# A change to a kernel

A Trainium2 kernel in Tile for eight cores. Each change is traced through the code before it is run; then its result is given, and at the end why.

## The inputs

From the reference program:

~~~python
D_MODEL = 1024
BATCH = 1
SEQ = 512
DEPTH = 2
CTX_LEN = 256
GRID_W = 64
HEAD_DIM = 64
A_Q_HEADS = 6
A_KV_HEADS = 2
F_GROUPS = 4
F_GROUP_CH = 64
C_Q_HEADS = 6
C_KV_HEADS = 2
WINDOW = 128
Q_BLOCK = 128
ROPE_THETA = 10000.0
AXIS_ROT = HEAD_DIM // 2
D_FF = -(-8 * D_MODEL // (3 * 256)) * 256
NORM_EPS = 1e-6
NEG_INF = -1e30
Q_A_W = A_Q_HEADS * HEAD_DIM
KV_A_W = A_KV_HEADS * HEAD_DIM
F_W = F_GROUPS * F_GROUP_CH
Q_C_W = C_Q_HEADS * HEAD_DIM
KV_C_W = C_KV_HEADS * HEAD_DIM
IN_WIDTH = Q_A_W + 2 * KV_A_W + F_W + Q_C_W + 2 * KV_C_W
MIX_WIDTH = Q_A_W + F_W + Q_C_W
kernel_name = 'hybrid_dit_global_fourier_window_heads'
_drawn_inputs = setup_float32
def setup_float32(seed: int = 0) -> dict:
    key = jax.random.key(0)
    ks = jax.random.split(key, 18)
    n = jax.random.normal
    f32 = jnp.float32
    return {
        'x': n(ks[0], (BATCH, SEQ, D_MODEL), f32),
        'c': n(ks[1], (BATCH, D_MODEL), f32),
        'ctx': n(ks[2], (BATCH, CTX_LEN, D_MODEL), f32),
        'c_ctx': n(ks[3], (D_MODEL,), f32),
        'w_ada': 0.02 * n(ks[4], (DEPTH, D_MODEL, 6 * D_MODEL), f32),
        'b_ada': 0.01 * n(ks[5], (DEPTH, 6 * D_MODEL), f32),
        'g_mix': 1.0 + 0.05 * n(ks[6], (DEPTH, D_MODEL), f32),
        'g_ffn': 1.0 + 0.05 * n(ks[7], (DEPTH, D_MODEL), f32),
        'w_in': n(ks[8], (DEPTH, D_MODEL, IN_WIDTH), f32) * D_MODEL ** -0.5,
        'q_norm': 1.0 + 0.05 * n(ks[9], (DEPTH, HEAD_DIM), f32),
        'k_norm': 1.0 + 0.05 * n(ks[10], (DEPTH, HEAD_DIM), f32),
        'sink': 0.5 * n(ks[11], (DEPTH, C_Q_HEADS), f32),
        'w_out': n(ks[12], (DEPTH, MIX_WIDTH, D_MODEL), f32) * MIX_WIDTH ** -0.5,
        'w_gate': n(ks[13], (DEPTH, D_MODEL, D_FF), f32) * D_MODEL ** -0.5,
        'w_up': n(ks[14], (DEPTH, D_MODEL, D_FF), f32) * D_MODEL ** -0.5,
        'w_down': n(ks[15], (DEPTH, D_FF, D_MODEL), f32) * D_FF ** -0.5,
        'g_final': 1.0 + 0.05 * n(ks[16], (D_MODEL,), f32),
    }
def setup_float32(seed=0):
    import zlib
    import numpy as np
    out = dict(_drawn_inputs(seed))
    spreads = {}
    factors = {'b_ada': 3.653, 'g_mix': 4.863, 'q_norm': 8.0, 'k_norm': 8.0, 'sink': 8.0}
    for name, (base, spread) in spreads.items():
        noise = np.random.default_rng([zlib.crc32(name.encode()), seed]).standard_normal(out[name].shape)
        drawn = base * np.exp(spread * noise) if base else spread * noise
        out[name] = __import__('jax').numpy.asarray(drawn.astype(out[name].dtype))
    for name, factor in factors.items():
        out[name] = (out[name] * factor).astype(out[name].dtype)
    return out
def setup_inputs():
    return {k: jnp.asarray(v).astype(jnp.bfloat16) for k, v in setup_float32(0).items()}
~~~

## The kernel

This version passes the check below.

~~~python
import numpy as np
import ml_dtypes
import concourse.bass as bass
import concourse.tile as tile
from concourse import mybir
from concourse.kernels.custom_comms import mesh
BF = mybir.dt.bfloat16
HF = mybir.dt.float16
F32 = mybir.dt.float32
ACT = mybir.ActivationFunctionType
OP = mybir.AluOpType
AX = mybir.AxisListType
G8 = [list(range(8))]
AX8 = ("core_a", "core_b", "hbm")
EPS = 1e-6
BIG = 1e30
def input_shard_spec():
    return {
        "w_ada": (None, AX8, None),
        "c": (None, AX8),
        "c_ctx": (AX8,),
        "w_gate": (None, None, AX8),
        "w_up": (None, None, AX8),
        "w_down": (None, AX8, None),
    }
def make_tables():
    t = {}
    inv = 10000.0 ** (-np.arange(0, 32, 2, dtype=np.float64) / 32)
    tok = np.arange(512)
    ang = np.concatenate([(tok // 64)[:, None] * inv, (tok % 64)[:, None] * inv], axis=-1)
    cs, sn = np.cos(ang), np.sin(ang)
    full = np.concatenate([cs, cs, -sn, sn], axis=-1).astype(np.float32)
    perm = tok.reshape(2, 2, 128).transpose(1, 0, 2).reshape(-1)
    t["rope"] = full.reshape(2, 2, 128, 128)
    t["ropek"] = full[perm].reshape(4, 128, 128)
    qmask = np.zeros((2, 2, 128, 2, 512), np.float32)
    kmask = np.zeros((2, 2, 128, 2, 4, 128), np.float32)
    for hf in range(2):
        qpos = 256 * hf + np.arange(256)
        ok = np.abs(qpos[:, None] - perm[None, :]) <= 128
        m = np.where(ok, 0.0, -BIG)
        qmask[1, hf] = m.reshape(2, 128, 512).transpose(1, 0, 2)
        kmask[1, hf] = m.reshape(2, 128, 4, 128).transpose(3, 0, 2, 1)
    t["qmask"] = qmask.reshape(4, 128, 1024).astype(ml_dtypes.bfloat16)
    t["kmask"] = kmask.reshape(4, 128, 1024).astype(ml_dtypes.bfloat16)
    flags = np.zeros((8, 128, 8), np.float32)
    for r in range(8):
        fa = 1.0 if r % 4 < 2 else 0.0
        flags[r, :, 0] = fa * 0.125
        flags[r, :, 1] = (1 - fa) * 0.125
        flags[r, :, 2] = fa
        flags[r, :, 3] = 1 - fa
        flags[r, :, 4] = -0.5 * fa
        flags[r, :, 5] = -BIG * fa
    t["flags"] = flags
    t["eye3"] = np.broadcast_to(np.eye(3, dtype=np.float32).reshape(1, 9), (128, 9)).copy()
    ch = np.arange(64)
    csc = np.zeros((8, 64, 64), np.float64)
    for r in range(8):
        n = (r % 2) * 32 + np.arange(32)
        a = 2 * np.pi * np.outer(ch, n) / 64
        csc[r, :, :32] = np.cos(a) / 8
        csc[r, :, 32:] = np.sin(a) / 8
    t["csc"] = csc.astype(np.float16)
    a = 2 * np.pi * ((perm[:, None] * perm[None, :]) % 512) / 512
    d = np.stack([np.cos(a), -np.sin(a)], axis=1) / np.sqrt(512.0)
    t["dftx"] = d.reshape(4, 128, 1024).astype(np.float16)
    o = np.arange(256)
    a = 2 * np.pi * ((o[:, None] * o[None, :]) % 256) / 256
    d = np.stack([np.cos(a), -np.sin(a)], axis=1) / 16.0
    t["dftc"] = d.reshape(2, 128, 512).astype(np.float16)
    t["ident"] = np.eye(128).astype(ml_dtypes.bfloat16)
    return t
def kernel(tc, ins, outs):
    nc = tc.nc
    V, S, P, T = nc.vector, nc.scalar, nc.gpsimd, nc.tensor
    tabs = {k: nc.inline_tensor(v, name="tab_" + k) for k, v in make_tables().items()}
    out = outs[0]
    S.preload_act_table_set("natural_log_exp_and_others")
    sy = nc.sync
    pid = sy.partition_id()
    hf = sy.snap(pid // 4)
    tt_ = sy.snap((pid // 2) % 2)
    gg = sy.snap(pid % 2)
    colq = sy.snap(tt_ * 896 + gg * 192)
    colk = sy.snap(tt_ * 896 + gg * 64 + 384)
    colf = sy.snap((pid // 2) * 64 + 640)
    mvar = sy.snap(tt_ * 2 + hf)
    hfv = V.snap(V.partition_id() // 4)
    import contextlib
    es = contextlib.ExitStack()
    with es:
        cst = es.enter_context(tc.sbuf_pool(name="cst", bufs=1))
        wrk = es.enter_context(tc.sbuf_pool(name="wrk", bufs=2))
        ps2 = es.enter_context(tc.psum_pool(name="ps2", bufs=2))
        ps1 = es.enter_context(tc.psum_pool(name="ps1", bufs=4))
        def two(dt=F32):
            return ps2.tile([128, 1024 if dt == F32 else 2048], dt, name="two", tag="two")
        def one(dt=F32):
            return ps1.tile([128, 512 if dt == F32 else 1024], dt, name="one", tag="one")
        turn = [0]
        def stream():
            turn[0] += 1
            return f"s{turn[0] % 4}"
        def bc(ap, axis, n):
            a = ap.unsqueeze(axis)
            shp = list(a.shape)
            shp[axis] = n
            return a.to_broadcast(shp)
        def big(shape, dt, name, tag=None):
            return cst.tile(shape, dt, name=name, tag=tag or name)
        ET = mybir.EngineType
        es.enter_context(tc.manual_schedule(engines={ET.PE, ET.DVE, ET.Activation, ET.SP}))
        cT = big([128, 2], BF, "cT")
        sy.dma_start(out=cT[:, 0:1], in_=ins["c"][0:1, :].rearrange("o p -> p o"))
        sy.dma_start(out=cT[:, 1:2], in_=ins["c_ctx"][:].unsqueeze(1))
        wada = [[big([128, 1024], BF, f"wada{i}{j}", f"wa{i}{j}") for j in range(2)] for i in range(6)]
        def load_wada(i):
            for j in range(2):
                o = (i % 3) * 2048 + j * 1024
                sy.dma_start(out=wada[i][j][:], in_=ins["w_ada"][i // 3, :, o : o + 1024])
        load_wada(0)
        xown = big([128, 1024], BF, "xown")
        xr = ins["x"][0].rearrange("(a q) d -> a q d", a=4)
        cr = ins["ctx"][0].rearrange("(h q) d -> h q d", h=2)
        for h in range(2):
            sy.dma_start(out=xown[64 + h * 16 : 80 + h * 16, :], in_=cr[h, bass.ds(pid * 16, 16), :])
        pidp = P.snap(P.partition_id() * 16)
        for i in range(4):
            P.dma_start(out=xown[i * 16 : i * 16 + 16, :], in_=xr[(i % 2) * 2 + i // 2, bass.ds(pidp, 16), :])
        ident = big([128, 128], BF, "ident")
        S.dma_start(out=ident[:], in_=tabs["ident"][:, :])
        rows = big([128, 2, 128], BF, "rows")
        gqk = big([128, 2, 2, 64], BF, "gqk")
        P.dma_start(out=gqk[:, 0], in_=ins["q_norm"][:, :].unsqueeze(0).to_broadcast([128, 2, 64]))
        P.dma_start(out=gqk[:, 1], in_=ins["k_norm"][:, :].unsqueeze(0).to_broadcast([128, 2, 64]))
        eye3 = big([128, 3, 3], F32, "eye3")
        P.dma_start(out=eye3[:].rearrange("p a b -> p (a b)"), in_=tabs["eye3"][:, :])
        gatet = big([1, 16], HF, "gatet")
        def sp_gate(ap):
            sy.dma_start(out=gatet[:], in_=ap)
        win, wf, wz = {}, {}, {}
        def load_win(l):
            win[l] = big([128, 8, 320], BF, f"win{l}", "win")
            wi = ins["w_in"][l].rearrange("(k p) f -> p k f", p=128)
            sy.dma_start(out=win[l][:, :, 192:256], in_=wi[:, :, bass.ds(colk, 64)])
            sy.dma_start(out=win[l][:, :, 256:320], in_=wi[:, :, bass.ds(colk + 128, 64)])
        def load_winq(l):
            wi = ins["w_in"][l].rearrange("(k p) f -> p k f", p=128)
            sy.dma_start(out=win[l][:, :, 0:192], in_=wi[:, :, bass.ds(colq, 192)])
        def load_wf(l):
            wf[l] = big([128, 8, 64], BF, f"wf{l}", "wf")
            wi = ins["w_in"][l].rearrange("(k p) f -> p k f", p=128)
            sy.dma_start(out=wf[l][:], in_=wi[:, :, bass.ds(colf, 64)])
        wout = {}
        def alloc_wout(l):
            wout[l] = big([128, 8, 1024], BF, f"wout{l}")
        def load_wout(l, i):
            k0, n, r0 = ((0, 3, 0), (3, 3, 640), (6, 2, 384))[i]
            sy.dma_start(out=wout[l][:, k0 : k0 + n, :], in_=ins["w_out"][l][r0 : r0 + 128 * n, :].rearrange("(k p) f -> p k f", p=128))
        wg, wu, wd = {}, {}, {}
        def alloc_ffn(l):
            wgu = big([128, 2, 8, 352], BF, f"wgu{l}")
            wg[l], wu[l] = wgu[:, 0], wgu[:, 1]
            wd[l] = big([128, 3, 1024], BF, f"wd{l}")
        def load_gu(l, i):
            sy.dma_start(out=(wg, wu)[i][l], in_=ins[("w_gate", "w_up")[i]][l].rearrange("(k p) f -> p k f", p=128))
        def load_wd(l):
            sy.dma_start(out=wd[l][:, 0:2, :], in_=ins["w_down"][l, 0:256, :].rearrange("(k p) f -> p k f", p=128))
            sy.dma_start(out=wd[l][0:96, 2, :], in_=ins["w_down"][l, 256:352, :])
        load_wf(0)
        load_win(0)
        ones = big([128, 128], HF, "ones")
        V.memset(ones[:], 1.0)
        epst = big([128, 1], F32, "epst")
        V.memset(epst[:], EPS)
        onet = big([128, 1], F32, "onet")
        V.memset(onet[:], 1.0)
        yk = big([128, 6, 128], HF, "yk")
        P.memset(yk[:, :, 64:67], -1.0)
        yq = big([128, 2, 3, 128], HF, "yq")
        P.memset(yq[:, :, :, 64:67], 0.0)
        vv = big([128, 6, 65], HF, "vv")
        P.memset(vv[:, :, 64:65], 1.0)
        def sigmoid(sg, src, hc):
            n = src.shape[0]
            V.tensor_scalar(hc, src, -80.0, None, op0=OP.max)
            S.activation(sg, hc, ACT.Exp, scale=-1.0)
            S.activation(sg, sg, ACT.Ln, bias=onet[0:n])
            S.activation(sg, sg, ACT.Exp, scale=-1.0)
        silf = big([128, 2], F32, "silf")
        chc = big([128, 2], F32, "chc")
        sigmoid(silf[:], cT[:], chc[:])
        V.tensor_tensor(silf[:], silf[:], chc[:], op=OP.mult)
        sil = big([128, 4], HF, "sil")
        V.tensor_copy(sil[:, 0:2], silf[:])
        V.tensor_tensor(sil[:, 2:4], silf[:], sil[:, 0:2], op=OP.subtract)
        identh = big([128, 128], HF, "identh")
        V.tensor_copy(identh[:], ident[:])
        S.dma_start(out=rows[0:96, 0, :], in_=ins["b_ada"][:, :].rearrange("l (m p) -> (l m) p", p=128))
        S.dma_start(out=rows[0:16, 1, :], in_=ins["g_mix"][:, :].rearrange("l (m p) -> (l m) p", p=128))
        S.dma_start(out=rows[16:32, 1, :], in_=ins["g_ffn"][:, :].rearrange("l (m p) -> (l m) p", p=128))
        S.dma_start(out=rows[32:40, 1, :], in_=ins["g_final"][:].rearrange("(m p) -> m p", p=128))
        mod = big([128, 2, 6, 8, 2], F32, "mod")
        modf = mod[:].rearrange("p l j k c -> p (l j k) c")
        bT = big([128, 96], F32, "bT")
        gT = big([128, 40], F32, "gT")
        def rows_T():
            pT = one(BF)
            T.transpose(pT[:, 0:96], rows[0:96, 0, :], ident[0:96, 0:96])
            T.transpose(pT[:, 128:168], rows[0:40, 1, :], ident[0:40, 0:40])
            V.tensor_copy(bT[:], pT[:, 0:96])
            V.tensor_copy(gT[:], pT[:, 128:168])
        gsc = big([128, 2, 2, 8, 2], F32, "gsc")
        def make_gsc(l, n):
            V.scalar_tensor_tensor(
                out=gsc[:, l, n], in0=mod[:, l, 1 + 3 * n], scalar=1.0,
                in1=bc(gT[:, 16 * n + 8 * l : 16 * n + 8 * l + 8], 2, 2), op0=OP.add, op1=OP.mult,
            )
        def ada_mm(m0, m1, nm):
            n = m1 - m0
            pa = one()
            for m in range(m0, m1):
                wi, cc = divmod(m, 16)
                T.matmul(pa[:, 4 * (m - m0) : 4 * (m - m0) + 4], lhsT=wada[wi][cc // 8][:, cc % 8 * 128 : cc % 8 * 128 + 128], rhs=sil[:], start=True, stop=True)
            part = big([128, 2 * n], F32, "part" + nm, "part")
            pv = pa[:, 0 : 4 * n].rearrange("p (n h c) -> p n h c", h=2, c=2)
            pt3 = part[:].rearrange("p (n c) -> p n c", c=2)
            V.tensor_copy(pt3, pv[:, :, 0, :])
            V.tensor_tensor(pt3, pt3, pv[:, :, 1, :], op=OP.add)
            allp = big([128, 8, 2 * n], F32, "allp" + nm, "allp")
            mesh.tile_mesh_allgather_device(tc, allp[:], part[:], "R p f -> S p R f", replica_groups=G8, stream=stream())
            def close():
                red = big([128, n, 2], F32, "red" + nm, "red")
                V.tensor_reduce(out=red[:].rearrange("p n c -> p (n c)"), in_=allp[:].rearrange("p r f -> p f r"), axis=AX.X, op=OP.add)
                V.tensor_tensor(modf[:, m0:m1, :], red[:], bc(bT[:, m0:m1], 2, 2), op=OP.add)
            return close
        hT = {}
        def fold_T(l):
            wt = big([64, 8, 128], HF, f"wfT{l}", "wfT")
            pt = one(BF)
            for k in range(8):
                T.transpose(pt[0:64, k * 128 : k * 128 + 128], wf[l][:, k, :], ident[:])
            return wt, pt
        def fold_c(wp):
            S.copy(wp[0][:].rearrange("p k f -> p (k f)"), wp[1][0:64, :])
        def fold_mm(l, wt):
            pf = one()
            for k in range(8):
                T.matmul(pf[:, k * 64 : k * 64 + 64], lhsT=wt[0][:, k, :], rhs=csc[:], start=True, stop=True)
            wz[l] = big([128, 8, 64], HF, f"wz{l}", "wz")
            S.copy(wz[l][:], pf[:].rearrange("p (k f) -> p k f", k=8))
        gn = big([128, 2, 2, 64], F32, "gn")
        snkf = big([128, 2, 3], F32, "snkf")
        def rope_tables(l):
            res_ = []
            for nm, w, src, n in (("k", 1, ropek, 4), ("q", 0, ropeq, 2)):
                c = big([128, n, 64], F32, f"c{nm}{l}", "c" + nm)
                s_ = big([128, n, 64], F32, f"s{nm}{l}", "s" + nm)
                P.tensor_tensor(c[:], src[:, :, 0:64], bc(gn[:, w, l, :], 1, n), op=OP.mult)
                P.tensor_tensor(s_[:, :, 0:32], src[:, :, 64:96], bc(gn[:, w, l, 32:64], 1, n), op=OP.mult)
                P.tensor_tensor(s_[:, :, 32:64], src[:, :, 96:128], bc(gn[:, w, l, 0:32], 1, n), op=OP.mult)
                res_ += [c, s_]
            return res_
        rt = {}
        kT = big([128, 6, 128], HF, "kT")
        qTx = big([128, 2, 3, 128], HF, "qTx")
        qTc = big([128, 3, 128], HF, "qTc")
        zz = big([128, 6, 64], HF, "zz")
        def k_mm(l, g):
            pq = one()
            for i in range(2):
                for k in range(8):
                    lh = hT[l][:, g // 2, k, i, :]
                    T.matmul(pq[:, i * 192 : i * 192 + 128], lhsT=lh, rhs=win[l][:, k, 192:320], start=(k == 0 and i == 0), stop=False, skip_group_check=True)
                    T.matmul(pq[:, i * 192 + 128 : i * 192 + 192], lhsT=lh, rhs=wz[l][:, k, :], start=False, stop=(k == 7), skip_group_check=True)
            return pq
        def q_own(l, ctx):
            n = 1 if ctx else 2
            ho = big([128, n, 8, 128], HF, f"ho{l}{n}", "ho2" if n == 2 else "odc")
            src = hT[l][:, 2:3] if ctx else hT[l][:, 0:2]
            V.tensor_copy(ho[:].rearrange("p t k q -> p (t k) q").unsqueeze(1), src.rearrange("p t k h q -> p h (t k) q")[:, bass.ds(hfv, 1)])
            return ho
        def q_mm(l, ho, n):
            pq = one()
            for i in range(n):
                for k in range(8):
                    T.matmul(pq[:, i * 192 : i * 192 + 192], lhsT=ho[:, i, k, :], rhs=win[l][:, k, 0:192], start=(k == 0 and i == 0), stop=(k == 7), skip_group_check=True)
            return pq
        def qk_first(pv, n, ct, st, tag):
            h = pv.shape[2]
            pool = wrk if h == 1 else cst
            sq = pool.tile([128, n, h, 64], F32, name="sq" + tag, tag=f"sq{h}")
            t1 = pool.tile([128, n, h, 64], F32, name="t1" + tag, tag=f"t1{h}")
            ss = wrk.tile([128, n, h], F32, name="ss", tag="ss" + tag)
            S.activation(sq[:], pv, ACT.Square)
            V.tensor_tensor(t1[:], pv, ct, op=OP.mult)
            V.tensor_reduce(out=ss[:], in_=sq[:], axis=AX.X, op=OP.add)
            if st is not None:
                V.tensor_tensor(sq[:, :, :, 0:32], pv[:, :, :, 32:64], st[:, :, :, 0:32], op=OP.mult)
                V.tensor_tensor(sq[:, :, :, 32:64], pv[:, :, :, 0:32], st[:, :, :, 32:64], op=OP.mult)
                (P if h == 1 else V).tensor_tensor(t1[:], t1[:], sq[:], op=OP.add)
            return t1, ss
        def scales(ss):
            S.activation(ss[:], ss[:], ACT.Ln, bias=epst[:], scale=1.0 / 64)
            S.activation(ss[:], ss[:], ACT.Exp, scale=flags[:, 4:5])
        def k_first(l, g, pq):
            p3 = pq[:, 0:384].rearrange("p (n f) -> p n f", n=2)
            pv = p3[:, :, 0:64].unsqueeze(2)
            if g == 4:
                ct, st = bc(bc(gn[:, 1, l, :], 1, 2), 2, 1), None
            else:
                ck, sk = rt[l][0], rt[l][1]
                ct, st = ck[:, g : g + 2, :].unsqueeze(2), sk[:, g : g + 2, :].unsqueeze(2)
            r = qk_first(pv, 2, ct, st, "k")
            S.copy(vv[:, g : g + 2, 0:64], p3[:, :, 64:128])
            S.copy(zz[:, g : g + 2, :], p3[:, :, 128:192])
            scales(r[1])
            return r
        def k_second(g, r):
            t1, ss = r
            V.tensor_tensor(yk[:, g : g + 2, 0:64], t1[:, :, 0, :], bc(ss[:, :, 0], 2, 64), op=OP.mult)
            for i in range(2):
                V.scalar_tensor_tensor(out=yk[:, g + i, 67:128], in0=t1[:, i, 0, 0:61], scalar=ss[:, i, 0:1], in1=yk[:, g + i, 0:61], op0=OP.mult, op1=OP.subtract)
        def k_T(g):
            pt = one(HF)
            for i in range(2):
                T.transpose(pt[:, i * 128 : i * 128 + 128], yk[:, g + i, :], identh[:])
            S.copy(kT[:, g : g + 2, :].rearrange("p a b -> p (a b)"), pt[:, 0:256])
        def q_first(l, pq, n):
            pv = pq[:, 0 : n * 192].rearrange("p (n h d) -> p n h d", n=n, h=3)
            if n == 1:
                ct, st = bc(bc(gn[:, 0, l, :], 1, 1), 2, 3), None
            else:
                ct, st = bc(rt[l][2][:], 2, 3), bc(rt[l][3][:], 2, 3)
            r = qk_first(pv, n, ct, st, f"q{n}")
            scales(r[1])
            return r
        def q_second(n, r):
            t1, ss = r
            V.tensor_tensor(yq[:, 0:n, :, 0:64], t1[:], bc(ss[:], 3, 64), op=OP.mult)
            V.tensor_copy(yq[:, 0:n, :, 67:128], yq[:, 0:n, :, 0:61])
        def q_T(n):
            pt = one(HF)
            for i in range(n):
                for h in range(3):
                    T.transpose(pt[:, (i * 3 + h) * 128 : (i * 3 + h) * 128 + 128], yq[:, i, h, :], identh[:])
            if n == 1:
                V.tensor_copy(qTc[:].rearrange("p h q -> p (h q)"), pt[:, 0:384])
            else:
                V.tensor_copy(qTx[:].rearrange("p t h q -> p (t h q)"), pt[:, 0:768])
        mx = big([128, 3, 3], F32, "mx")
        mxb = big([128, 3, 3], HF, "mxb")
        esk = big([128, 3, 3], F32, "esk")
        def s_pass(qi, h):
            p = two()
            T.matmul(p[:, 0:512], lhsT=qTx[:, qi, h, :], rhs=kT[:, 0:4, :], start=True, stop=False)
            T.matmul(p[:, 0:512], lhsT=ident[:], rhs=qmask[:, qi, :], start=False, stop=True)
            T.matmul(p[:, 512:768], lhsT=qTx[:, qi, h, :], rhs=kT[:, 4:6, :], start=True, stop=True)
            V.tensor_reduce(out=mx[:, qi, h : h + 1], in_=p[:, 0:768], axis=AX.X, op=OP.max)
        def s_pass_c():
            p = two()
            for h in range(3):
                T.matmul(p[:, h * 256 : h * 256 + 256], lhsT=qTc[:, h, :], rhs=kT[:, 4:6, :], start=(h != 1), stop=True, skip_group_check=True)
            V.tensor_reduce(out=mx[:, 2, :], in_=p[:, 0:768].rearrange("p (h k) -> p h k", h=3), axis=AX.X, op=OP.max)
        def q_of(qi):
            return qTx[:, qi] if qi < 2 else qTc[:]
        def inject(l, qi):
            V.tensor_tensor(mxb[:, qi, :], mx[:, qi, :], snkf[:, l, :], op=OP.max)
            dg = wrk.tile([128, 3, 3], HF, name="dg", tag="dg")
            V.tensor_tensor(dg[:], bc(mxb[:, qi, :], 1, 3), eye3[:], op=OP.mult)
            pm = one(HF)
            for h in range(3):
                T.transpose(pm[64:67, h * 128 : h * 128 + 128], dg[:, h, :], identh[:])
            V.tensor_tensor(esk[:, qi, :], snkf[:, l, :], mxb[:, qi, :], op=OP.subtract)
            V.tensor_copy(q_of(qi)[64:67].rearrange("p h q -> p (h q)"), pm[64:67, 0:384])
        def warm(n):
            p = one()
            for _ in range(n):
                T.matmul(p[:, 0:512], lhsT=identh[:], rhs=bc(ones[:], 1, 4), start=True, stop=True)
        pTc = big([128, 2, 384], HF, "pTc")
        def st_pass(qi, pt, kts, i0=0):
            qT = q_of(qi).rearrange("p h q -> p (h q)")
            p = two()
            for i in range(2):
                kt = kts[i]
                o = p[:, i * 512 : i * 512 + 384]
                T.matmul(o, lhsT=kT[:, kt, :], rhs=qT, start=True, stop=kt >= 4)
                if kt < 4:
                    T.matmul(o, lhsT=ident[:], rhs=bc(kmask[:, qi, kt, :], 1, 3), start=False, stop=True)
            S.activation(pt, p[:].rearrange("p (i f) -> p i f", i=2)[:, :, 0:384], ACT.Exp)
        def pv_pass(po, pt, kts, first, last):
            for i in range(2):
                for h in range(3):
                    T.matmul(po[:, h * 65 : h * 65 + 65], lhsT=pt[:, i, h * 128 : h * 128 + 128], rhs=vv[:, kts[i], :],
                             start=(first and i == 0 and h == 0), stop=(last and i == 1), skip_group_check=True)
        def o_out(po, qi, dst):
            po3 = po[:, 0:195].rearrange("p (h d) -> p h d", h=3)
            den = wrk.tile([128, 3], F32, name="den", tag="den")
            V.tensor_tensor(den[:], po3[:, :, 64], esk[:, qi, :], op=OP.add)
            V.reciprocal(den[:], den[:])
            V.tensor_tensor(dst.rearrange("p (h d) -> p h d", h=3), po3[:, :, 0:64], bc(den[:], 2, 64), op=OP.mult)
        def fourier(dst, dft, k0, nk):
            pf = one()
            for m in range(nk):
                for kt in range(nk):
                    for c in range(2):
                        T.matmul(pf[:, m * 32 : m * 32 + 32], lhsT=dft[:, kt, c, m * 128 : m * 128 + 128], rhs=zz[:, k0 + kt, c * 32 : c * 32 + 32],
                                 start=(m == 0 and kt == 0 and c == 0), stop=(kt == nk - 1 and c == 1), skip_group_check=True)
            V.tensor_copy(dst, pf[:, 0 : nk * 32].rearrange("p (m f) -> p m f", m=nk))
        resx = [big([128, 8, 32], F32, f"res{c}") for c in range(3)]
        res = [r[:] for r in resx]
        def load_res():
            px = one(BF)
            for k in range(8):
                T.transpose(px[:, k * 96 : k * 96 + 96], xown[0:96, k * 128 : k * 128 + 128], ident[0:96, 0:96])
            pxv = px[:, 0:768].rearrange("p (k c q) -> p k c q", k=8, c=3)
            for c in range(3):
                S.copy(res[c], pxv[:, :, c, :])
        def n_sq(c):
            sq = wrk.tile([128, 8, 32], HF, name="nsq", tag="nsq")
            S.activation(sq[:], res[c], ACT.Square)
            return sq
        def n_t(c, gs):
            t = wrk.tile([128, 8, 32], F32, name="nt", tag="nt")
            V.tensor_tensor(t[:], res[c], bc(gs, 2, 32), op=OP.mult)
            return t
        def n_mm(sq):
            p = one()
            for k in range(8):
                T.matmul(p[:, 0:32], lhsT=ones[:], rhs=sq[:, k, :], start=(k == 0), stop=(k == 7))
            ri = wrk.tile([128, 32], F32, name="nri", tag="nri")
            S.activation(ri[:], p[:, 0:32], ACT.Ln, bias=epst[:], scale=1.0 / 1024)
            S.activation(ri[:], ri[:], ACT.Exp, scale=-0.5)
            return ri
        def n_out(t, ri, sh, dst):
            if sh is None:
                V.tensor_tensor(dst, t[:], bc(ri[:], 1, 8), op=OP.mult)
            else:
                V.tensor_tensor(t[:], t[:], bc(ri[:], 1, 8), op=OP.mult)
                V.tensor_tensor(dst, t[:], bc(sh, 2, 32), op=OP.add)
        rx = [big([128, 8, 8, 32], HF, f"rx{c}") for c in range(3)]
        hsrc = [big([128, 8, 32], HF, f"hsrc{c}") for c in range(3)]
        ysrc, yrec = {}, {}
        def h_t(l, n, c):
            return n_t(c, gsc[:, l, n, :, 1 if c == 2 else 0])
        def h_out(l, n, c, t, ri):
            n_out(t, ri, mod[:, l, 3 * n, :, 1 if c == 2 else 0], hsrc[c][:])
            mesh.tile_mesh_allgather_device(
                tc, rx[c][:].rearrange("p s k q -> p s (k q)"), hsrc[c][:].rearrange("p k q -> p (k q)"),
                "R p f -> S p R f", replica_groups=G8, stream=stream())
        def norm_a(l, n, c):
            return n_sq(c), h_t(l, n, c)
        def norm_b(l, n, c, st):
            h_out(l, n, c, st[1], n_mm(st[0]))
        acts = {}
        def gu(l, c, f):
            n = 128 if f < 2 else 96
            if f == 0:
                acts[c] = wrk.tile([128, 3, 256], HF, name="act", tag="act")
            p = one()
            for w, o in ((wg[l], 0), (wu[l], 256)):
                for k in range(8):
                    T.matmul(p[0:n, o : o + 256], lhsT=w[:, k, f * 128 : f * 128 + n], rhs=rx[c][:, :, k, :], start=(k == 0), stop=(k == 7))
            sg = wrk.tile([128, 256], F32, name="sg", tag="sg")
            up = wrk.tile([128, 256], F32, name="up", tag="up")
            sigmoid(sg[0:n], p[0:n, 0:256], up[0:n])
            V.tensor_tensor(up[0:n], up[0:n], p[0:n, 256:512], op=OP.mult)
            V.tensor_tensor(acts[c][0:n, f, :], sg[0:n], up[0:n], op=OP.mult)
        def down(l, c):
            act = acts[c]
            if c not in ysrc:
                ysrc[c] = [big([128, 8, 4, 32], HF, f"ysrc{c}{i}", f"wa{c}{i}") for i in range(2)]
                yrec[c] = [big([128, 8, 128], HF, f"yrec{c}{i}", f"wa{3 + c}{i}") for i in range(2)]
            for ft in range(0, 8, 2):
                p = one()
                for i in range(2):
                    for f in range(3):
                        n = 128 if f < 2 else 96
                        T.matmul(p[:, i * 256 : i * 256 + 256], lhsT=wd[l][0:n, f, (ft + i) * 128 : (ft + i) * 128 + 128], rhs=act[0:n, f, :], start=(f == 0), stop=(f == 2))
                e = S.copy if ft < 4 else V.tensor_copy
                e(ysrc[c][ft // 4][:, :, ft % 4 : ft % 4 + 2, :].rearrange("p s k q -> p k s q"), p[:, 0:512].rearrange("p (k s q) -> p k s q", k=2, s=8))
                if ft % 4 == 2:
                    i = ft // 4
                    mesh.tile_mesh_alltoall_device(tc, yrec[c][i][:], ysrc[c][i][:].rearrange("p s k q -> p s (k q)"), replica_groups=G8, stream=stream())
        def reduce_y(l, c):
            cond = 1 if c == 2 else 0
            p = one()
            for i in range(2):
                for r in range(8):
                    T.matmul(p[:, i * 128 : i * 128 + 128], lhsT=identh[:], rhs=yrec[c][i][:, r, :], start=(r == 0 and i == 0), stop=(r == 7), skip_group_check=True)
            t = wrk.tile([128, 8, 32], F32, name="yt", tag="yt")
            V.tensor_tensor(t[:], p[:, 0:256].rearrange("p (k q) -> p k q", k=8), bc(mod[:, l, 5, :, cond], 2, 32), op=OP.mult)
            V.tensor_tensor(res[c], res[c], t[:], op=OP.add)
        oT = {}
        def f_T(l, fd, ctx):
            w = 32 if ctx else 64
            p = one(HF)
            for k in range(2):
                T.transpose(p[:, k * w : k * w + w], fd[:, 4 * k : 4 * k + 4, :].rearrange("p r f -> p (r f)"), identh[0:w, 0:w])
            pv = p[:, 0 : 2 * w].rearrange("p (k q) -> p k q", k=2)
            for c in ((2,) if ctx else (0, 1)):
                oT[c] = big([128, 8, 32], HF, f"oT{l}{c}", f"oT{c}")
                V.tensor_copy(oT[c][:, 6:8, :], pv if ctx else pv[:, :, c * 32 : c * 32 + 32])
        def op_T(c, od):
            p = one(HF)
            pv = p[:, 0:192].rearrange("p (k q) -> p k q", k=6)
            o4 = od.rearrange("p (h t) f -> p h (t f)", h=2)
            for k in range(6):
                for h in range(2):
                    T.transpose(pv[:, k, h * 16 : h * 16 + 16], o4[:, h, k * 128 : k * 128 + 128], identh[0:16, 0:16])
            V.tensor_copy(oT[c][:, 0:6, :], pv)
        def op_mm(l, c):
            pp = one()
            for ft in range(8):
                for k in range(8):
                    T.matmul(pp[:, ft * 32 : ft * 32 + 32], lhsT=wout[l][:, k, ft * 128 : ft * 128 + 128], rhs=oT[c][:, k, :], start=(ft == 0 and k == 0), stop=(k == 7), skip_group_check=True)
            return pp
        def op_res(l, c, pp):
            t = wrk.tile([128, 8, 32], F32, name="yt", tag="yt")
            V.tensor_tensor(t[:], pp[:, 0:256].rearrange("p (k q) -> p k q", k=8), bc(mod[:, l, 2, :, 1 if c == 2 else 0], 2, 32), op=OP.mult)
            V.tensor_tensor(res[c], res[c], t[:], op=OP.add)
            return norm_a(l, 1, c)
        def a2a(src, dst, pat):
            mesh.tile_mesh_alltoall_device(tc, dst, src, pat, replica_groups=G8, stream=stream())
        PO, PF = "R (S j) c -> S j R c", "R (S j) t c -> S (t j) R c"
        st = {}
        def relayout(l, c):
            for i in range(2):
                V.tensor_copy(hT[l][:, c, :, i, :].rearrange("p k (s j) -> p k s j", s=8), rx[c][:, :, :, i * 16 : i * 16 + 16].rearrange("p s k j -> p k s j"))
        close_a = ada_mm(0, 16, "a")
        csc = big([64, 64], HF, "csc")
        V.memset(csc[:], 0.0)
        sy.dma_start(out=csc[:], in_=tabs["csc"][bass.ds(pid, 1)].rearrange("o c f -> (o c) f"))
        load_winq(0)
        flags = big([128, 8], F32, "flags")
        sy.dma_start(out=flags[:], in_=tabs["flags"][bass.ds(pid, 1)].rearrange("o p f -> (o p) f"))
        ropek = big([128, 4, 128], F32, "ropek")
        sy.dma_start(out=ropek[:], in_=tabs["ropek"].rearrange("a p f -> p a f"))
        ropeq = big([128, 2, 128], F32, "ropeq")
        sy.dma_start(out=ropeq[:], in_=tabs["rope"][bass.ds(hf, 1)].rearrange("o t p f -> p (o t) f"))
        snk = big([128, 2, 3], BF, "snk")
        sy.dma_start(out=snk[:], in_=ins["sink"][:, bass.ds(gg * 3, 3)].unsqueeze(0).to_broadcast([128, 2, 3]))
        rows_T()
        load_res()
        wt0 = fold_T(0)
        close_a()
        make_gsc(0, 0)
        sqs = {2: n_sq(2), 0: n_sq(0)}
        t2 = h_t(0, 0, 2)
        ri = n_mm(sqs[2])
        t0 = h_t(0, 0, 0)
        h_out(0, 0, 2, t2, ri)
        sqs[1] = n_sq(1)
        ri = n_mm(sqs[0])
        t1 = h_t(0, 0, 1)
        h_out(0, 0, 0, t0, ri)
        ri = n_mm(sqs[1])
        h_out(0, 0, 1, t1, ri)
        fold_c(wt0)
        warm(6)
        fold_mm(0, wt0)
        warm(5)
        sp_gate(rx[1][0:1, 0, 0, 0:16])
        for i in (1, 2):
            load_wada(i)
        dftc = big([128, 2, 2, 256], HF, "dftc")
        sy.dma_start(out=dftc[:].rearrange("p k c m -> p k (c m)"), in_=tabs["dftc"].rearrange("k p f -> p k f"))
        qmask = big([128, 2, 512], BF, "qmask")
        sy.dma_start(out=qmask[:].rearrange("p a b -> p (a b)"), in_=tabs["qmask"][bass.ds(mvar, 1)].rearrange("o p f -> (o p) f"))
        kmask = big([128, 2, 4, 128], BF, "kmask")
        sy.dma_start(out=kmask[:].rearrange("p a b c -> p (a b c)"), in_=tabs["kmask"][bass.ds(mvar, 1)].rearrange("o p f -> (o p) f"))
        dftx = big([128, 4, 2, 512], HF, "dftx")
        sy.dma_start(out=dftx[:].rearrange("p k c m -> p k (c m)"), in_=tabs["dftx"].rearrange("k p f -> p k f"))
        alloc_wout(0)
        for i in range(3):
            load_wout(0, i)
        alloc_ffn(0)
        load_gu(0, 0)
        load_gu(0, 1)
        load_wd(0)
        for i in (3, 4, 5):
            load_wada(i)
        V.tensor_scalar(gn[:, 0], gqk[:, 0], flags[:, 0:1], flags[:, 1:2], op0=OP.mult, op1=OP.add)
        V.tensor_scalar(gn[:, 1], gqk[:, 1], flags[:, 2:3], flags[:, 3:4], op0=OP.mult, op1=OP.add)
        V.tensor_scalar(snkf[:], snk[:], flags[:, 3:4], flags[:, 5:6], op0=OP.mult, op1=OP.add)
        rt[0] = rope_tables(0)
        hT[0] = big([128, 3, 8, 2, 128], HF, "hT0", "hT")
        relayout(0, 2)
        pkc = k_mm(0, 4)
        relayout(0, 0)
        pk0 = k_mm(0, 0)
        rkc = k_first(0, 4, pkc)
        relayout(0, 1)
        hox = q_own(0, False)
        pk1 = k_mm(0, 2)
        pqx = q_mm(0, hox, 2)
        rk0 = k_first(0, 0, pk0)
        k_second(4, rkc)
        k_T(4)
        rk1 = k_first(0, 2, pk1)
        k_second(0, rk0)
        k_T(0)
        rqx = q_first(0, pqx, 2)
        hoc = q_own(0, True)
        pqc = q_mm(0, hoc, 1)
        k_second(2, rk1)
        k_T(2)
        q_second(2, rqx)
        q_T(2)
        osc = big([128, 192], HF, "osc")
        fsc = big([128, 2, 32], HF, "fsc")
        odc = big([16, 8, 192], HF, "odcx", "odc")
        fdc = big([32, 8, 32], HF, "fdc")
        def attention_x(l, fillers):
            fill = iter(fillers)
            def nxt():
                f = next(fill, None)
                if f:
                    f()
            osrc = [big([128, 192], HF, f"osrc{l}{t}", f"osrc{t}") for t in range(2)]
            fsrc = big([128, 4, 32], HF, f"fsrc{l}", "fsrc")
            odt = big([16, 2, 8, 192], HF, f"odst{l}", "hT")
            odst = [odt[:, t] for t in range(2)]
            fdst = big([64, 8, 32], HF, f"fdst{l}", "fdst")
            pT_ = big([128, 2, 6, 384], HF, f"pT_{l}", "pT")
            pairs = ((0, 1), (2, 3), (4, 5))
            s_pass(0, 0)
            s_pass(0, 1)
            nxt()
            s_pass(0, 2)
            nxt()
            fourier(fsrc[:], dftx, 0, 4)
            a2a(fsrc[:], fdst[:], PF)
            s_pass(1, 0)
            inject(l, 0)
            S.activation(esk[:, 0, :], esk[:, 0, :], ACT.Exp)
            nxt()
            po = [None, None]
            st_pass(0, pT_[:, 0, 0:2], pairs[0])
            s_pass(1, 1)
            st_pass(0, pT_[:, 0, 2:4], pairs[1])
            po[0] = one()
            pv_pass(po[0], pT_[:, 0, 0:2], pairs[0], True, False)
            s_pass(1, 2)
            st_pass(0, pT_[:, 0, 4:6], pairs[2])
            inject(l, 1)
            pv_pass(po[0], pT_[:, 0, 2:4], pairs[1], False, False)
            nxt()
            S.activation(esk[:, 1, :], esk[:, 1, :], ACT.Exp)
            pv_pass(po[0], pT_[:, 0, 4:6], pairs[2], False, True)
            o_out(po[0], 0, osrc[0][:])
            a2a(osrc[0][:], odst[0], PO)
            st_pass(1, pT_[:, 1, 0:2], pairs[0])
            nxt()
            st_pass(1, pT_[:, 1, 2:4], pairs[1])
            po[1] = one()
            pv_pass(po[1], pT_[:, 1, 0:2], pairs[0], True, False)
            nxt()
            st_pass(1, pT_[:, 1, 4:6], pairs[2])
            nxt()
            f_T(l, fdst[:], False)
            pv_pass(po[1], pT_[:, 1, 2:4], pairs[1], False, False)
            pv_pass(po[1], pT_[:, 1, 4:6], pairs[2], False, True)
            o_out(po[1], 1, osrc[1][:])
            a2a(osrc[1][:], odst[1], PO)
            nxt()
            return odst
        def fc_0():
            st["rqc"] = q_first(0, pqc, 1)
            q_second(1, st["rqc"])
            q_T(1)
        def fc_01():
            fourier(fsc[:], dftc, 4, 2)
            a2a(fsc[:], fdc[:], PF)
            st["b"] = ada_mm(16, 48, "b")
        def fc_02():
            s_pass_c()
            inject(0, 2)
            S.activation(esk[:, 2, :], esk[:, 2, :], ACT.Exp)
        def fc_1():
            st_pass(2, pTc[:], (4, 5))
            poc = one()
            pv_pass(poc, pTc[:], (4, 5), True, True)
            o_out(poc, 2, osc[:])
            a2a(osc[:], odc[:], PO)
        def fc_2():
            f_T(0, fdc[:], True)
            st["b"]()
            make_gsc(0, 1)
        def fc_3():
            op_T(2, odc[:])
        def fc_4():
            st["p"] = op_mm(0, 2)
            st[2] = op_res(0, 2, st["p"])
        def fc_5():
            norm_b(0, 1, 2, st[2])
        odst = attention_x(0, [fc_0, fc_01, fc_02, fc_1, fc_2, fc_3, fc_4, fc_5])
        rt[1] = rope_tables(1)
        op_T(0, odst[0])
        pp = op_mm(0, 0)
        st[0] = op_res(0, 0, pp)
        gu(0, 2, 0)
        norm_b(0, 1, 0, st[0])
        op_T(1, odst[1])
        pp = op_mm(0, 1)
        st[1] = op_res(0, 1, pp)
        gu(0, 2, 1)
        norm_b(0, 1, 1, st[1])
        gu(0, 2, 2)
        alloc_ffn(1)
        alloc_wout(1)
        def gate(c, f):
            sp_gate(acts[c][0:1, f, 0:16])
        gate(2, 2)
        load_wf(1)
        load_win(1)
        close_c = ada_mm(48, 96, "c")
        gu(0, 0, 0)
        gate(0, 0)
        load_winq(1)
        down(0, 2)
        gu(0, 0, 1)
        gate(0, 1)
        load_wout(1, 0)
        close_c()
        make_gsc(1, 0)
        make_gsc(1, 1)
        gu(0, 0, 2)
        gate(0, 2)
        load_wout(1, 1)
        gu(0, 1, 0)
        gate(1, 0)
        load_wout(1, 2)
        reduce_y(0, 2)
        st[2] = norm_a(1, 0, 2)
        down(0, 0)
        norm_b(1, 0, 2, st[2])
        gu(0, 1, 1)
        gate(1, 1)
        load_gu(1, 0)
        gu(0, 1, 2)
        wt1 = fold_T(1)
        fold_c(wt1)
        reduce_y(0, 0)
        st[0] = norm_a(1, 0, 0)
        fold_mm(1, wt1)
        down(0, 1)
        norm_b(1, 0, 0, st[0])
        hT[1] = big([128, 3, 8, 2, 128], HF, "hT1", "hT")
        relayout(1, 2)
        pkc = k_mm(1, 4)
        relayout(1, 0)
        pk0 = k_mm(1, 0)
        reduce_y(0, 1)
        st[1] = norm_a(1, 0, 1)
        warm(2)
        norm_b(1, 0, 1, st[1])
        rkc = k_first(1, 4, pkc)
        rk0 = k_first(1, 0, pk0)
        k_second(4, rkc)
        k_second(0, rk0)
        warm(3)
        k_T(4)
        k_T(0)
        warm(3)
        relayout(1, 1)
        hox = q_own(1, False)
        pk1 = k_mm(1, 2)
        pqx = q_mm(1, hox, 2)
        rk1 = k_first(1, 2, pk1)
        rqx = q_first(1, pqx, 2)
        k_second(2, rk1)
        k_T(2)
        q_second(2, rqx)
        q_T(2)
        sp_gate(hT[1][0:1, 1, 0, 0, 0:16])
        load_gu(1, 1)
        load_wd(1)
        odst = attention_x(1, [])
        op_T(0, odst[0])
        pp = op_mm(1, 0)
        st[0] = op_res(1, 0, pp)
        norm_b(1, 1, 0, st[0])
        op_T(1, odst[1])
        pp = op_mm(1, 1)
        st[1] = op_res(1, 1, pp)
        gu(1, 0, 0)
        norm_b(1, 1, 1, st[1])
        gu(1, 0, 1)
        gu(1, 0, 2)
        gu(1, 1, 0)
        down(1, 0)
        gu(1, 1, 1)
        gu(1, 1, 2)
        fin = big([32, 2, 1024], BF, "fin", "ho2")
        fall = [big([32, 8, 1024], BF, f"fall{c}", f"wout{c}") for c in range(2)]
        ov = out[0].rearrange("(h t s q) d -> t h q s d", h=2, t=2, s=8)
        def final(c, st_):
            pfin = one(BF)
            yb = wrk.tile([128, 8, 32], BF, name="yb", tag="yb")
            n_out(st_[1], n_mm(st_[0]), None, yb[:])
            for k in range(8):
                T.transpose(pfin[0:32, k * 128 : k * 128 + 128], yb[:, k, :], ident[:])
            V.tensor_copy(fin[:, c], pfin[0:32])
            mesh.tile_mesh_allgather_device(tc, fall[c][:], fin[:, c], "R p f -> S p R f", replica_groups=G8, stream=stream())
        def store(c):
            for h in range(2):
                (sy if h == 0 else S).dma_start(out=ov[c, h], in_=fall[c][h * 16 : h * 16 + 16])
        reduce_y(1, 0)
        st[0] = (n_sq(0), n_t(0, gT[:, 32:40]))
        down(1, 1)
        final(0, st[0])
        reduce_y(1, 1)
        st[1] = (n_sq(1), n_t(1, gT[:, 32:40]))
        final(1, st[1])
        store(0)
        store(1)
~~~

## The check

Each version is built for the chip and then run in the instruction-level simulator with its race detector on. The run must end, and the outputs must be finite and agree with the reference within bounds. A version can fail by a data race, a semaphore race, a deadlock, NaN or inf, wrong values, a read of memory that it has not written, or a refusal by the build. The simulator fills memory that was never written with NaN and refuses most reads of bytes that still belong to an earlier tile. Tile gives a tile its slot at its first write; tiles of one tag take their slots in the order in which the code first writes them, while other ready work may be reordered; a deadlock over slots is found when the kernel is built. The race detector takes semaphore waits and drains, with what follows from them, as order. Queue order serves between TensorE's matmuls and transposes, except in the row-tile case below; on another engine it does not order a compute instruction's write after an earlier compute instruction's read, whatever the distance. It also counts as data races, when nothing orders them, two engines on one PSUM bank and 32-partition quadrant, reads included; two matmuls from different row tiles of one tiling mode into one bank and quadrant; and two Pool instructions in which different Q7 cores both read or both write the same 16 partitions, the cores being counted from each operand's start partition. A wait on an engine's compute instruction covers its earlier compute instructions. Most reads of SBUF or PSUM bytes last written under another tensor's name are refused, padding included.

## Change 1, to the kernel above

~~~diff
--- before.py
+++ after.py
@@ -271,7 +271,7 @@
             pq = one()
             for i in range(2):
                 for k in range(8):
-                    lh = hT[l][:, g // 2, k, i, :]
+                    lh = rx[(0, 1, 2)[g // 2]][:, :, k, i * 16 : i * 16 + 16]
                     T.matmul(pq[:, i * 192 : i * 192 + 128], lhsT=lh, rhs=win[l][:, k, 192:320], start=(k == 0 and i == 0), stop=False, skip_group_check=True)
                     T.matmul(pq[:, i * 192 + 128 : i * 192 + 192], lhsT=lh, rhs=wz[l][:, k, :], start=False, stop=(k == 7), skip_group_check=True)
             return pq
~~~

### Trace

1. There is one hunk, inside `k_mm`. The stationary operand `lh` was `hT[l][:, g // 2, k, i, :]`, a [128,128] fp16 slice of the relaid tile under tag "hT". It becomes `rx[(0, 1, 2)[g // 2]][:, :, k, i * 16 : i * 16 + 16]`, a [128,8,16] view of the allgather destination. Moving operands, the PSUM tile `pq`, start flags, column ranges and pool tags are untouched, and `relayout` stays.

2. Does the index pick the right buffer? The calls use g = 4, 0 and 2 in each layer. `g // 2` gives 2, 0 and 1, so the tuple gives `rx[2]`, `rx[0]` and `rx[1]`. The old code used `hT[l][:, 2]`, `[:, 0]` and `[:, 1]`, which `relayout(l, c)` fills from `rx[c]` with the same c. The mapping agrees.

3. Are the columns in the same order? `rx[c]` is [128, 8 s, 8 k, 32 q]. `relayout` writes `hT[l][:, c, k, i, s*16+j]` from `rx[c][:, s, k, i*16+j]`.
   - First trip, k=0, i=0: the new view walks s with step 256 and j with step 1, from offset 0. Column 16 is s=1, j=0, at element 256, which is what hT held at column 16.
   - Middle trip, k=4, i=0: the start is 4*32 = 128, and column 127 is 128 + 7*256 + 15 = 1935.
   - Last trip, k=7, i=1: the start is 7*32 + 16 = 240, and column 127 is 240 + 1792 + 15 = 2047, the last element of the 2048.
   
   Nothing runs out of bounds, and the values are identical because `relayout` is an fp16 to fp16 copy.

4. Is the operand legal? Partitions come from dim 0 alone, all 128. The later dims are [256,8] and [1,16], 128 columns in all, so the output still covers 128 partitions. The SBUF page of the Trainium skill describes an operand as a start address plus step/count pairs and reports stationary operands measured with a later stepped dim. The 256-element step fits 16 bits and also lies inside the fast-weight-load range. Start offsets are multiples of 16 fp16 elements, so they are aligned. The dtype pairing is fp16 against the same bf16 `win` and fp16 `wz` as before. How the builder's own matmul check counts a three-dim `lhsT` is not printed. The moving side already takes such views, as in `rhs=rx[c][:, :, k, :]`, but that does not settle the stationary side.

5. Who writes these bytes before the read? In layer 0, `h_out(0, 0, c, ...)` issues the allgather into `rx[c][:]` for c = 2, 0, 1, all before `k_mm(0, 4)`. In layer 1, `norm_b(1, 0, 2)` and `norm_b(1, 0, 0)` precede `k_mm(1, 4)` and `k_mm(1, 0)`, and `norm_b(1, 0, 1)` precedes `k_mm(1, 2)`. TensorE now depends on the arrival itself instead of on VectorE's copy. Tile derives that edge, just as for `gu`, a TensorE reader of the same tiles under the same name.

6. Can a peer overwrite `rx[c]` while these matmuls still read it? The next writers are `norm_b(0, 1, c)`, then `norm_b(1, 0, c)`, then, for c = 0 and 1, `norm_b(1, 1, c)`. `norm_b(0, 1, 2)` is `fc_5`, reached only after `op_res(0, 2, ...)`, whose data comes from attention output, hence from `pkc`, hence from these matmuls. The x tiles follow the same chain. For `rx[1]` in layer 1, `k_mm(1, 2)` feeds `rk1`, `kT`, attention and then `norm_b(1, 1, 1)`. Other cores' senders also need this core's alltoall contribution, and the local reads are tracked accesses that the collective's destination must wait for. The overwrite is closed.

7. Is there a cycle over slots? Tag "hT" has one buffer, shared by hT0, odst0, hT1 and odst1. hT0 loses its TensorE readers and keeps `q_own`, a VectorE read issued before `attention_x`, so release comes no later in the code. `hT[1][:, 2]` is now written and never read, which breaks no rule. `sp_gate(hT[1][0:1, 1, ...])` still reads bytes written by `relayout(1, 1)`. No TensorE instruction moves, and none waits on something issued after it.

8. Are the neighbours in PSUM unchanged? `pq` still opens with `start=(k == 0 and i == 0)`, and the 32 matmuls per call keep their columns, so the accumulation bits behave as before.

9. Weighing up: no fault was found. The riskiest new access is TensorE reading `rx[c]` directly, against the next allgather into it. It is closed by the chain through `norm_b(l, 1, c, st[c])`, with the builder's treatment of a three-dim stationary view as the residual doubt. The forecast is a pass.

Verdict before the run: it passes the check (chance of passing: 89 in 100).

### Result

The version was refused by the build.

~~~text
AssertionError: matmul: the stationary operand (lhsT) lowers to [[2048, 128], [256, 8], [1, 16]], which must be a [K, M] pattern with exactly one free dimension (got 3 dims including the partition dim); slice or rearrange lhsT so its free dims merge (the compiler back end: "RHS AP can only have one free dimension")
~~~

## Trying a fix

The build refuses the matmul because `lhsT` lowers to `[[2048, 128], [256, 8], [1, 16]]`, three dims where a stationary operand may have one free dim. Step 4 named this doubt without deciding it. The changed line in `k_mm` sets it off. In `rx[c]`, laid out (s, k, q), one rank's 16 columns have step 1, while the next rank starts 256 elements on; merging would need 16. Both `k_mm` matmuls take this `lh`, for every g. A repair has to place column s*16+j at a uniform step for fixed k and i. Each rank's run is 256 elements, which is 16 values of j times 16 pairs (k, i). If `hsrc[c]` holds them as (j, k, i), s and j merge at step 16. The gather needs no edit, and only `relayout` must read the new order. `gu` reads gathers with n = 1, so their order can stay.

~~~diff
--- before.py
+++ after.py
@@ -272,5 +272,5 @@
             for i in range(2):
                 for k in range(8):
-                    lh = rx[(0, 1, 2)[g // 2]][:, :, k, i * 16 : i * 16 + 16]
+                    lh = rx_kin((0, 1, 2)[g // 2])[:, k, i, :]
                     T.matmul(pq[:, i * 192 : i * 192 + 128], lhsT=lh, rhs=win[l][:, k, 192:320], start=(k == 0 and i == 0), stop=False, skip_group_check=True)
                     T.matmul(pq[:, i * 192 + 128 : i * 192 + 192], lhsT=lh, rhs=wz[l][:, k, :], start=False, stop=(k == 7), skip_group_check=True)
@@ -443,8 +443,17 @@
         hsrc = [big([128, 8, 32], HF, f"hsrc{c}") for c in range(3)]
         ysrc, yrec = {}, {}
+        def rx_kin(c):
+            return rx[c][:].rearrange("p s k q -> p (s k q)").rearrange("p (n k i) -> p k i n", k=8, i=2)
         def h_t(l, n, c):
             return n_t(c, gsc[:, l, n, :, 1 if c == 2 else 0])
         def h_out(l, n, c, t, ri):
-            n_out(t, ri, mod[:, l, 3 * n, :, 1 if c == 2 else 0], hsrc[c][:])
+            sh = mod[:, l, 3 * n, :, 1 if c == 2 else 0]
+            if n == 0:
+                V.tensor_tensor(t[:], t[:], bc(ri[:], 1, 8), op=OP.mult)
+                V.tensor_tensor(
+                    hsrc[c][:].rearrange("p k q -> p (k q)").rearrange("p (j k i) -> p k i j", j=16, k=8),
+                    t[:].rearrange("p k (i j) -> p k i j", i=2), bc(bc(sh, 2, 2), 3, 16), op=OP.add)
+            else:
+                n_out(t, ri, sh, hsrc[c][:])
             mesh.tile_mesh_allgather_device(
                 tc, rx[c][:].rearrange("p s k q -> p s (k q)"), hsrc[c][:].rearrange("p k q -> p (k q)"),
@@ -528,5 +537,5 @@
         def relayout(l, c):
             for i in range(2):
-                V.tensor_copy(hT[l][:, c, :, i, :].rearrange("p k (s j) -> p k s j", s=8), rx[c][:, :, :, i * 16 : i * 16 + 16].rearrange("p s k j -> p k s j"))
+                V.tensor_copy(hT[l][:, c, :, i, :], rx_kin(c)[:, :, i, :])
         close_a = ada_mm(0, 16, "a")
         csc = big([64, 64], HF, "csc")
~~~

For fixed k and i the stationary view should lower to `[[2048, 128], [16, 128]]`, ending at element 15 + 127*16 = 2047. Its columns keep the order s*16+j, so masks and tables still match. No tile grows and the collective's operands stay contiguous. The new risk is the VectorE add over three free dims, a form `qk_first` already uses. A race on `rx[c]` hidden by the refusal is also possible, but the next gather waits for tracked reads. Chance of passing: 86 in 100.

The patched version passed the check.

The run confirms that the build takes the new stationary view and that values and order hold in the simulator; the patched version was not run on a chip. The patch cures the fault and keeps `k_mm` reading `rx[c]`. It gives up one layout for all gathers. "only `relayout` must read the new order" is false: `k_mm` reads it too. `relayout(1, 2)` now fills bytes that nothing reads, and could be dropped.

## Why change 1 failed

The deciding rule is the builder's own, printed in its message: a stationary operand is a [K, M] pattern whose free dims merge into one. Before the change `relayout` protected these lines. It copied the same values into `hT[l][:, c, k, i, :]`, where `(s j)` is one contiguous run of columns.

On a chip. The build refuses this version, so no program exists and nothing reaches a chip.

The trace in hindsight. Step 4 went wrong. It formed the right pattern, "[256,8] and [1,16], 128 columns in all", and called it describable because operands carry several step/count pairs and a stepped later dim was measured on stationary operands. That is the general operand form; the SBUF page tells which bytes such an operand reads, not which form the builder accepts for `lhsT`. The step then left the builder's check open, and step 9 ranked it below the overwrite of `rx[c]` and forecast a pass over it.

The printed code pointed the other way: in the kernel before the change every matmul's `lhsT`, such as `ho[:, i, k, :]`, `wout[l][:, k, ft * 128 : ft * 128 + 128]` and `pt[:, i, h * 128 : h * 128 + 128]`, has one free dim, while multi-dim views such as `rx[c][:, :, k, :]` stand only as `rhs`. This was a warning and not a proof, since the builder's rule is first printed in the message.

The index arithmetic in steps 2 and 3 recounts correctly. The refused version never ran, so it tested none of steps 5 to 8. The patched version keeps the direct reads of `rx[c]` by TensorE and passes, which bears out their conclusions on ordering, slots and PSUM for the simulator.

To carry over. When a change points a matmul's `lhsT` at a different view, lower it to step/count pairs and check that the free dims merge into exactly one. A multi-dim view accepted as `rhs` is no evidence for `lhsT`.
